# A change to a kernel

A Trainium2 kernel in raw Bass. Each change is traced through the code before it is run; then its result is given, and at the end why.

## The inputs

From the reference program:

~~~python
D_MODEL = 1024
BATCH = 1
SEQ = 1024
DEPTH = 2
GRID_W = 64
CTX_LEN = 256
N_EVEN = (DEPTH + 1) // 2
N_ODD = DEPTH // 2
EPS = 1e-6
ROPE_BASE = 10000.0
Q_BLOCK = 128
FFN_HIDDEN = ((8 * D_MODEL + 3 * 256 - 1) // (3 * 256)) * 256
HG_WIDTH = D_MODEL // 2
HG_HEAD_DIM = 128
HG_HEADS = HG_WIDTH // HG_HEAD_DIM
HG_CHUNK = 64
HY_WIDTH = D_MODEL - HG_WIDTH
HY_BANDS = 16
HY_EMB = 2 * HY_BANDS + 1
HY_FILTER_DIM = 64
HY_TARGET = 1e-2
HY_STEEP_PCT = 0.3
HY_GENTLE_PCT = 1.5
EVEN_IN = 5 * HG_WIDTH + 3 * HY_WIDTH
EVEN_OUT = HG_WIDTH + HY_WIDTH
DA_WIDTH = D_MODEL // 2
DA_HEAD_DIM = 64
DA_HEADS = DA_WIDTH // (2 * DA_HEAD_DIM)
DA_V_DIM = 2 * DA_HEAD_DIM
MLA_HEADS = 4
MLA_NOPE = 64
MLA_ROPE = 32
MLA_V = 128
MLA_Q_RANK = D_MODEL // 4
MLA_KV_RANK = D_MODEL // 8
ODD_IN = 3 * DA_WIDTH + MLA_Q_RANK + MLA_KV_RANK + MLA_ROPE
ODD_OUT = DA_HEADS * DA_V_DIM + MLA_HEADS * MLA_V
kernel_name = 'hybrid_hgrn2_hyena_diffattn_mla_dit'
~~~

The reference program's inputs, by name, type and shape:

~~~text
x: float32 [1, 1024, 1024]
c: float32 [1, 1024]
ctx: float32 [1, 256, 1024]
c_ctx: float32 [1024]
ada_w: float32 [2, 1024, 6144]
ada_b: float32 [2, 6144]
norm_mix_g: float32 [2, 1024]
norm_ffn_g: float32 [2, 1024]
ffn_w_gu: float32 [2, 1024, 5632]
ffn_w_down: float32 [2, 2816, 1024]
ev_w_in: float32 [1, 1024, 4096]
ev_w_out: float32 [1, 1024, 1024]
hg_lower_bound: float32 [1, 2, 512]
hg_out_norm_g: float32 [1, 128]
hy_short_w: float32 [1, 3, 1536]
hy_short_b: float32 [1, 1536]
hy_filt_w1: float32 [1, 33, 64]
hy_filt_b1: float32 [1, 64]
hy_filt_freq1: float32 [1, 64]
hy_filt_w2: float32 [1, 64, 64]
hy_filt_b2: float32 [1, 64]
hy_filt_freq2: float32 [1, 64]
hy_filt_w3: float32 [1, 64, 1024]
hy_skip: float32 [1, 512]
od_w_in: float32 [1, 1024, 1952]
od_w_out: float32 [1, 1024, 1024]
da_lambda: float32 [1, 4, 64]
da_subln_g: float32 [1, 128]
mla_q_norm_g: float32 [1, 256]
mla_w_uq: float32 [1, 256, 384]
mla_kv_norm_g: float32 [1, 128]
mla_w_ukv: float32 [1, 128, 768]
final_norm_g: float32 [1024]
~~~

## The kernel

This version passes the check below. Parts that the changes do not touch are left out, as marked.

~~~python
import math
from contextlib import ExitStack
import numpy as np
import concourse.bass as bass
from concourse import mybir
F32 = mybir.dt.float32
F32R = mybir.dt.float32r
ALU = mybir.AluOpType
ACT = mybir.ActivationFunctionType
AX = mybir.AxisListType
P = 128
D = 1024
KT = D // P
LAT, CTX = 1024, 256
TOK = LAT + CTX
NT = TOK // P
LT = LAT // P
# ... lines 18 to 26 left out
HW = 512
# ... lines 28 to 30 left out
LEVELS = 7
# ... lines 32 to 38 left out
V2_MIX, V2_FFN, V2_SW, V2_SB, V2_SKIP, V2_HG, V2_SUB, V2_QN, V2_KVN = 0, 16, 32, 68, 80, 84, 85, 86, 88
# ... lines 40 to 57 left out
def constants():
# ... lines 59 to 64 left out
    for L in (LAT, CTX):
        tt = np.linspace(0.0, 1.0, L, dtype=f)[:, None]
# ... lines 67 to 106 left out
    out["rope_da"] = np.ascontiguousarray(np.stack([np.tile(c, (2, 1)), np.tile(sn, (2, 1))], 1))
# ... lines 108 to 116 left out
class Steps:
    def __init__(self, eng, sem):
        self.eng, self.sem, self.base, self.k = eng, sem, 0, 0
    def done(self, ins):
        ins.then_inc(self.sem, 1)
        self.k += 1
    def settle(self):
        self.eng.wait_ge(self.sem, self.base + self.k)
    def link(self, ins):
        self.done(ins)
        self.settle()
    def enter(self, i, per):
        self.saved, self.per = self.base + self.k, per
        self.base, self.k = self.saved + i * per, 0
# ... lines 131 to 137 stand in the diff
            return ctx.enter_context(nc.semaphore(name))
        fence = ctx.enter_context(nc.sbuf_tensor("fence", [P, 212000 - 128], mybir.dt.uint8))
# ... lines 140 to 142 left out
        class Area:
            def __init__(self, at):
                self.at = at
            def __call__(self, name, shape, dt=F32):
                n = int(np.prod(shape[1:])) * size[dt]
                t = nc.alloc_sbuf_tensor_at(name, shape, dt, offset=self.at)
# ... lines 149 to 156 left out
        ident = keep("ident", [P, P])
        ones = keep("ones", [P, P])
        vc1 = keep("vc1", [P, V1_ROWS])
        vc2 = keep("vc2", [P, V2_ROWS])
# ... lines 161 to 164 left out
        lam = keep("lam", [P, 8])
# ... lines 166 to 171 left out
        ALL = ctx.enter_context(nc.psum_tensor("ALL", [P, 8 * 512], F32))
        PS = [ALL[:, b * 1536:(b + 1) * 1536] for b in range(2)]
        PM = ALL[:, 3072:4096]
# ... lines 175 to 182 left out
        def enter(eng, name):
            if BEFORE[name]:
                eng.wait_ge(phase_done, BEFORE[name])
# ... lines 186 to 192 stand in the diff
            "in0": slab_in(T["ev_w_in"][0]), "out0": slab_in(T["ev_w_out"][0]),
            "in1": slab_in(T["od_w_in"][0]), "out1": slab_in(T["od_w_out"][0]),
# ... lines 195 to 197 left out
        def sp_slab(sp, n, src, dst=None):
            b, use = n
            sp.wait_ge(w_ready[b], use)
            sp.dma_start(raw[b][:] if dst is None else dst(b), src).then_inc(raw_full[b], 16)
        def sp_linear(sp, name, src, slabs):
# ... lines 203 to 222 left out
        def pool_slab(pool, b, n, freed):
            pool.wait_ge(raw_full[b], 16 * (n + 1) if isinstance(n, int) else n * 16 + 16)
# ... lines 225 to 302 left out
        def norm_pairs(dve, name):
            z = NORMS.index(name)
            n = LAT if len(norm_chunks(name)) == 2 else TOK
            for p in range(NP):
# ... lines 307 to 309 left out
                dve.tensor_tensor(ntmp[p % 2][:, :n], square(2 * p)[:, :n], square(2 * p + 1)[:, :n], ALU.add).then_inc(s_pair, 1)
        def norm_act(act, st, name, split=True):
# ... lines 312 to 320 left out
            act.activation(nrs[:, :n], nrs[:, :n], ACT.Exp, scale=-0.5).then_inc(s_root, 1)
# ... lines 322 to 339 left out
        def norm_dve(dve, st, name):
# ... lines 341 to 345 left out
            def scale(k):
# ... lines 347 to 487 left out
        fspec = scratch["fspec"]
# ... lines 489 to 669 left out
        def in0_sp(sp):
            src = w_src["in0"]
# ... lines 672 to 699 left out
        def in0_dve(dve, st):
            enter(dve, "in0")
            with dve.Fori(0, A1) as i:
                st.enter(i, 4 * KT)
                for b in range(2):
                    dve.wait_ge(aw_full[b], i * 16 + (AW0 + 1) * 16)
                    dve.wait_ge(apart_used[b], i)
                    for k in range(KT):
                        for seg in range(2):
                            w, c, dst = aw1[b][:, k, :], csc[:, k, seg:seg + 1], apart[b][:, seg, :]
# ... lines 710 to 752 left out
        def mix_act(act, l, n):
            enter(act, f"mix{l}")
            with act.Fori(0, KT // 2) as i:
                for b in range(2):
                    act.wait_ge(m_full[b], 16 * (l * (KT // 2) + i + 1))
                    act.activation(AH[:, i * 2 + b, :n], mst[b][:, :n], ACT.Copy).then_inc(m_high[b], 1)
# ... lines 759 to 834 left out
        def ffn_act(act, l):
# ... lines 836 to 838 left out
            def up(g, par, u):
                for j in range(2):
# ... lines 841 to 845 left out
                    act.activation(HH[:, par * 2 + j, :n], hid[:, :n], ACT.Copy).then_inc(hh_there, 1)
# ... lines 847 to 853 left out
        def ffn_dve(dve, l):
# ... lines 855 to 867 left out
            def dn(u):
                for k in range(KT):
                    b = k % 2
                    dve.wait_ge(acc_full[b], u + k // 2 + 1)
                    gated_add(dve, PS[b], k, lambda seg: mod[:, l * 48 + 40 + k, seg:seg + 1], n).then_inc(acc_free[b], 1)
# ... lines 873 to 880 left out
                dve.wait_ge(acc_free[b], use + 6 * FG)
# ... lines 882 to 898 stand in the diff
        is_used = [sem(f"is_used{b}") for b in range(2)]
        spec_there = sem("spec_there")
# ... lines 901 to 919 stand in the diff
                sp.dma_start(fsl[b][:], fspec[LT + b]).then_inc(ds_full[b], 16)
            for n, (seg, th, kk) in enumerate(INV):
                b, use = n % 2, n // 2
                sp.wait_ge(spec_full[b], LT // 2 + 1) if use == 0 else sp.wait_ge(is_used[b], use)
# ... lines 924 to 964 stand in the diff
                dve.wait_ge(spec_full[b], use + 1)
                st.done(dve.tensor_tensor(ftmp[0][:], ur, fr, ALU.mult))
                st.done(dve.tensor_tensor(ftmp[1][:], ui, fi, ALU.mult))
                st.done(dve.tensor_tensor(ftmp[2][:], ur, fi, ALU.mult))
                st.link(dve.tensor_tensor(ftmp[3][:], ui, fr, ALU.mult))
                dve.sem_inc(spec_read[b], 1)
# ... lines 971 to 1029 stand in the diff
                pe.wait_ge(ds_full[b], use * 32 + 32)
                pe.wait_ge(spec_read[b], use)
                n = len(tts)
                for q in range(2):
                    for m, tt in enumerate(tts):
                        ins = pe.matmul(PS[b][:, q * 512:(q + 1) * 512], dslab[b][:, q, m, :], uTok[:, tt, :],
# ... lines 1036 to 1040 left out
            for b in range(CT):
                forward(b, LT // 2, range(LT, NT))
# ... lines 1043 to 1049 stand in the diff
                    pe.wait_ge(y_read, 1)
# ... lines 1051 to 1057 stand in the diff
                                        stop=(kk == count - 1 and q == 1), skip_group_check=True)
                st.link(ins) if kk == count - 1 else ins.then_inc(is_used[b], 1)
                if kk == count - 1:
                    pe.sem_inc(y_full, 1)
# ... lines 1062 to 1078 left out
        UPD = 3
# ... lines 1080 to 1084 left out
        GROUPS = [(d, list(zip(ORDER[d], ORDER[d][1:]))[g * UPD:(g + 1) * UPD])
                  for g in range((NT - 1) // UPD) for d in range(2)]
        NG = len(GROUPS)
# ... lines 1088 to 1100 left out
        def halves(ap, l):
            return ap.rearrange("p (n a h) -> p n a h", a=2, h=1 << l)
# ... lines 1103 to 1120 stand in the diff
            def load(dst, h, tile, full):
                sp.dma_start(dst, zT[of(h, 1, tile)]).then_inc(full, 16)
# ... lines 1123 to 1127 left out
            with sp.Fori(0, HEADS - 1) as i:
# ... lines 1129 to 1138 left out
                sp.dma_start(mixT[i], gtmp[:]).then_inc(mo_stored, 16)
            sp.wait_ge(mo_there, HEADS)
            sp.dma_start(mixT[HEADS - 1], gtmp[:]).then_inc(mo_stored, 16)
        def hgrn_act(act, st):
            enter(act, "hgrn")
            def turned(h, g):
                act.wait_ge(kd_turned, of(h, NG, g + 1))
                if g >= 2:
                    act.wait_ge(upd_full, of(h, NG, g - 1))
                act.activation(kdTok[g % 2][:].rearrange("p n c -> p (n c)"), KD_ACC, ACT.Copy).then_inc(kd_tok, 1)
            def start(h):
                act.wait_ge(gh_full, of(h, 32, 48))
                if h[1]:
                    act.wait_ge(gq_used, of(h, 1, 0))
                st.link(act.activation(gk[:], gz[:], ACT.Abs))
                st.link(act.activation(gk[:], gk[:], ACT.Exp, scale=-1.0))
                act.activation(gk[:], gk[:], ACT.Ln, bias=1.0).then_inc(softp, 1)
                act.wait_ge(log_there, of(h, 1, 1))
                act.activation(gk[:], gz[:], ACT.Exp, scale=-1.0).then_inc(k_there, 1)
                act.wait_ge(cum_there, of(h, 1, 1))
                st.done(act.activation(gdec[:, 0, :], gcum[:, 0, P - 1::P], ACT.Exp))
                st.done(act.activation(gdec[:, 1, :], gcum[:, 1, 0::P], ACT.Exp))
                st.settle()
            def body(h):
                for s in range(1, NS):
                    act.wait_ge(arg_there, of(h, NS, s if s == 1 else s + 1))
                    act.activation(garg[s % 2][:], garg[s % 2][:], ACT.Exp).then_inc(fac_there, 1)
                    if s == 1:
                        act.wait_ge(arg_there, of(h, NS, 2))
                        act.activation(glog[:], glog[:], ACT.Exp).then_inc(kdec_there, 1)
                        act.wait_ge(v_turned, of(h, 1, 1))
                        act.activation(vTok[:].rearrange("p n c -> p (n c)"), PS[1][:, 0:TOK], ACT.Copy).then_inc(v_tok, 1)
                    if s >= 3:
                        turned(h, s - 3)
                act.wait_ge(qk_there, of(h, NS, NS - 1))
                act.activation(garg[0][:], gcum[:], ACT.Exp).then_inc(qdec_there, 1)
                for g in range(NS - 3, NG):
                    turned(h, g)
                act.wait_ge(gg_full, of(h, 16, 16))
                act.activation(gg[:], gg[:], ACT.Silu).then_inc(gate_there, 1)
            def end(h):
                act.wait_ge(o_full, of(h, 1, 1))
                st.done(act.activation(gqe[0][:], PS[0][:, 0:TOK], ACT.Square))
                st.done(act.activation(gtmp[:], PS[0][:, 0:TOK], ACT.Copy))
                st.settle()
                act.sem_inc(osq_there, 1)
# ... lines 1185 to 1191 stand in the diff
            enter(pool, "hgrn")
            PER = 4 * LEVELS + 2
# ... lines 1194 to 1224 left out
        def hgrn_dve(dve, st):
# ... lines 1226 to 1231 left out
            def start(h):
                dve.wait_ge(softp, of(h, 1, 1))
                st.done(dve.scalar_tensor_tensor(glog[:], gz[:], 0.0, gk[:], ALU.min, ALU.subtract))
                st.link(dve.scalar_tensor_tensor(gz[:], gz[:], 0.0, gk[:], ALU.max, ALU.add))
                dve.sem_inc(log_there, 1)
                st.done(dve.tensor_tensor_scan(gcum[:, 0, :], keepm[:], glog[:, 0, :], 0.0, ALU.mult, ALU.add))
                st.link(dve.tensor_tensor_scan(gcum[:, 1, ::-1], keepm[:], glog[:, 1, ::-1], 0.0, ALU.mult, ALU.add))
                dve.sem_inc(cum_there, 1)
                dve.wait_ge(k_there, of(h, 1, 1))
                st.link(dve.tensor_tensor(gke[0][:], gk[:, 0, :], gk[:, 1, :], ALU.add))
                dve.sem_inc(qk_there, 1)
            def factors(h, s):
                l = s - 1
                dve.wait_ge(fac_there, of(h, LEVELS, s))
                if s >= 2:
                    dve.wait_ge(step_full, of(h, NS, s - 1))
# ... lines 1248 to 1254 left out
            def collect(h, s):
                mask = lmask[:, s, :].unsqueeze(1).broadcast_to([P, NT, P])
                dst = attn if s == 0 else gtmp
                dve.wait_ge(step_full, of(h, NS, s + 1))
                if s == 1:
                    dve.wait_ge(mo_stored, of(h, 16, 0))
# ... lines 1261 to 1265 left out
            def states(h, g):
                d, pairs = GROUPS[g]
                dve.wait_ge(upd_full, of(h, NG, g + 1))
# ... lines 1269 to 1272 left out
            def body(h):
                dve.wait_ge(gq_full, of(h, 16, 16))
                for s in range(1, NS):
                    factors(h, s)
                    if s == 1:
                        dve.wait_ge(kdec_there, of(h, 1, 1))
                        st.link(dve.tensor_tensor(glog[:], glog[:], gk[:], ALU.mult))
                        dve.sem_inc(kd_there, 1)
                    collect(h, s - 1)
                    if s >= 4:
                        states(h, s - 4)
                dve.wait_ge(qdec_there, of(h, 1, 1))
                for d in range(2):
                    st.done(dve.tensor_tensor(garg[0][:, d, :], garg[0][:, d, :], gq[:], ALU.mult))
                st.settle()
                dve.sem_inc(gq_used, 1)
                collect(h, NS - 1)
                for g in range(NS - 4, NG):
                    states(h, g)
                dve.sem_inc(state_there, 1)
            def end(h):
                dve.wait_ge(oroot, of(h, 1, 1))
                st.link(dve.tensor_tensor(gtmp[:], gtmp[:], groot[:], ALU.mult))
# ... lines 1296 to 1302 stand in the diff
            def step(h, s):
                pe.wait_ge(qk_there, of(h, NS, s + 1))
                if s == 1:
                    pe.wait_ge(v_tok, of(h, 1, 1))
                if s >= 2:
                    pe.wait_ge(step_read, of(h, NS, s - 1))
# ... lines 1309 to 1313 left out
            def turn(h, g):
                d, pairs = GROUPS[g]
                pe.wait_ge(kd_there, of(h, 1, 1))
                pe.wait_ge(kd_tok, of(h, NG, g))
# ... lines 1318 to 1320 left out
            def update(h, g):
                pe.wait_ge(kd_tok, of(h, NG, g + 1))
                pe.wait_ge(upd_read, of(h, NG, g))
# ... lines 1324 to 1355 left out
            pe.wait_ge(oss_full, HEADS)
            leave(pe)
        ta = Area(AREA)
        aq, ak, av = ta("aq", [P, TOK]), ta("ak", [P, TOK]), ta("av", [P, TOK])
        qr, kr = ta("qr", [P, LAT]), ta("kr", [P, TOK])
# ... lines 1361 to 1364 left out
        vtk = ta("vtk", [P, NT, P])
        od = ta("od", [P, LT, P])
        amo = ta("amo", [P, LAT])
        rope_da, rope_mla = ta("rope_da", [P, 2, LAT]), ta("rope_mla", [96, 2, LAT])
# ... lines 1369 to 1372 left out
        at_full, ah_full, ah_used = sem("at_full"), sem("ah_full"), sem("ah_used")
        rot_full, qk_rot, kctx_there = sem("rot_full"), sem("qk_rot"), sem("kctx_there")
        vt_full, vt_there = sem("vt_full"), sem("vt_there")
        s_full, s_max, p_done, pd_there, t_full, pt_ready, pv_full, o_read = (
            sem("s_full"), sem("s_max"), sem("p_done"), sem("pd_there"), sem("t_full"), sem("pt_ready"), sem("pv_full"), sem("o_read"))
        od_sq, od_root, od_there, od_turned, amo_stored = (
            sem("od_sq"), sem("od_root"), sem("od_there"), sem("od_turned"), sem("amo_stored"))
        lat_in, lat_sq, lat_ss, lat_root, kr_zero, kr_rot = (
            sem("lat_in"), sem("lat_sq"), sem("lat_ss"), sem("lat_root"), sem("kr_zero"), sem("kr_rot"))
        mq_full, mq_copied = sem("mq_full"), sem("mq_copied")
        N_TAB = 4
        DU, MU = 2 * LT, LT
        def attn_sp(sp):
            enter(sp, "attn")
            for k in range(2):
                sp.dma_start(cqn[:, k, :], zT[12 + k]).then_inc(lat_in, 16)
            sp.dma_start(ckvn[:], zT[14]).then_inc(lat_in, 16)
            for dst, name in ((rope_da, "rope_da"), (rope_mla, "rope_mla"), (rot_da, "rot_da"), (rot_mla, "rot_mla")):
                sp.dma_start(dst[:], T[name]).then_inc(at_full, 16)
            sp.wait_ge(kr_zero, 1)
            sp.dma_start(krr[64:96, :], zT[15][64:96, :]).then_inc(lat_in, 16)
            with sp.Fori(0, 4) as h:
                sp.wait_ge(qk_rot, h * 2)
                sp.wait_ge(kctx_there, h)
                sp.wait_ge(vt_full, h)
                sp.dma_start(aq[:], zT[h]).then_inc(ah_full, 16)
                sp.dma_start(ak[:], zT[h + 4]).then_inc(ah_full, 16)
# ... lines 1400 to 1406 stand in the diff
        OUT = slice(7 * 512, 7 * 512 + P)
        def tiles_pe(pe, sb, tb, J, parts):
            for i in range(LT + 2):
                if i < LT:
                    pe.wait_ge(p_done, sb + i * J)
                    for j in range(J):
                        lo, hi = parts[j]
                        chunks = FULL_CHUNKS if j == 0 else [(256, 512), (768, 512), (0, 256)]
                        for at, w in chunks:
                            if j and at == 0:
                                pe.wait_ge(s_max, sb + i * J + 1)
                            ins = pe.matmul(ALL[:, j * TOK + at:j * TOK + at + w], qr[lo:hi, i * P:(i + 1) * P],
                                            kr[lo:hi, at:at + w], start=True, stop=True, skip_group_check=True)
# ... lines 1420 to 1439 left out
        def tiles_act(act, sb, tb, J, scale):
            for i in range(LT + 1):
                for j in range(J):
                    if i < LT:
                        act.wait_ge(s_full, sb + (i + 1) * J)
                        act.wait_ge(s_max, sb + (i * J + j + 1))
                        act.wait_ge(pd_there, tb + i)
                        act.activation(prob[j][:], ALL[:, j * TOK:(j + 1) * TOK], ACT.Exp, bias=amax[:, 2 + j:3 + j],
                                       scale=scale, accum_out=rsum[:, i * J + j:i * J + j + 1]).then_inc(p_done, 1)
                if i >= 1:
                    t = i - 1
                    for m, (s0, n, col) in enumerate(TURN):
                        act.wait_ge(t_full, tb * 3 + (t * 3 + m + 1))
                        if t >= 2:
                            act.wait_ge(pv_full, tb + t - 1)
                        act.activation(probT[t % 2][:, s0 * P:(s0 + n) * P], ALL[:, col:col + n * P],
                                       ACT.Copy).then_inc(pt_ready, 1)
        def tiles_dve(dve, st, sb, tb, J, scale):
            for i in range(LT + 2):
                if 1 <= i <= LT:
# ... lines 1460 to 1466 left out
                    if J == 2:
                        st.done(ins)
                        c1 = slice(t * J + 1, t * J + 2)
# ... lines 1470 to 1472 left out
                if i < LT:
                    for j in range(J):
# ... lines 1475 to 1477 left out
                        dve.tensor_scalar(amax[:, 2 + j:3 + j], amax[:, j:j + 1], -scale, None, ALU.mult).then_inc(s_max, 1)
                if i >= 2:
                    t = i - 2
                    dve.wait_ge(pv_full, tb + t + 1)
                    dve.tensor_copy(od[:, t, :], ALL[:, OUT]).then_inc(o_read, 1)
            dve.wait_ge(o_read, tb + LT)
        def tile_steps(J):
            return LT * (1 + J) + (2 * LT if J == 2 else 0)
        def attn_pe(pe, st):
# ... lines 1487 to 1494 left out
            for at, w in LAT_CHUNKS:
# ... lines 1496 to 1521 stand in the diff
                ins.then_inc(mq_full, 1)
# ... lines 1523 to 1542 stand in the diff
            enter(act, "attn")
            for k, dst in enumerate((pd[0], pd[1], probT[0])):
                act.wait_ge(lat_in, 64)
                act.activation(dst[:], cqn[:, k, :] if k < 2 else ckvn[:], ACT.Square).then_inc(lat_sq, 1)
            act.wait_ge(lat_ss, 1)
            st.done(act.activation(prob[0][:], PS[0][:, 0:TOK], ACT.Ln, bias=eps_col[:, 0:1], scale=1.0 / 256))
            st.link(act.activation(prob[1][:], PS[1][:, 0:TOK], ACT.Ln, bias=eps_col[:, 0:1], scale=1.0 / 128))
            for b in range(2):
# ... lines 1551 to 1586 stand in the diff
            st.done(dve.tensor_tensor(arot[:acc.shape[0], 0:LAT], acc, tab[:, 1, :], ALU.mult))
            st.link(dve.tensor_tensor(dst, src, tab[:, 0, :], ALU.mult))
            return dve.tensor_tensor(dst, dst, arot[:acc.shape[0], 0:LAT], ALU.add)
        def attn_dve(dve, st):
# ... lines 1591 to 1595 left out
            for k in range(2):
                st.done(dve.scalar_tensor_tensor(cqn[:, k, :], cqn[:, k, :], vc2[:, V2_QN + k:V2_QN + k + 1], prob[0][:],
                                                 ALU.mult, ALU.mult))
            st.link(dve.scalar_tensor_tensor(ckvn[:], ckvn[:], vc2[:, V2_KVN:V2_KVN + 1], prob[1][:], ALU.mult, ALU.mult))
            dve.wait_ge(kr_rot, 1)
# ... lines 1601 to 1633 stand in the diff
        xo_there = [sem(f"xo_there{b}") for b in range(2)]
        out_stored = [sem(f"out_stored{b}") for b in range(2)]
        out_rows = out.rearrange("a (t p) d -> (a t) p d", p=P)
        def final_dve(dve, st):
# ... lines 1638 to 1640 left out
            with dve.Fori(0, LT // 2) as i:
                st.enter(i, 2)
                for b in range(2):
                    cols = bass.ds(i * (2 * P) + b * P, P)
# ... lines 1645 to 1659 left out
        def final_act(act, st):
            norm_act(act, st, "final", split=False)
            with act.Fori(0, LT // 2) as i:
                for b in range(2):
                    act.wait_ge(tile_turned[b], NT // 2 + i + 1)
                    act.wait_ge(out_stored[b], i * 16)
                    act.activation(xrow[b][:], PS[b][:, 0:D], ACT.Copy).then_inc(tile_read[b], 1)
# ... lines 1667 to 1761 left out
def kernel(**inputs):
# ... lines 1763 to 1774 left out
    scratch = {n: nc.dram_tensor(n + "_dram", s, _mybir.dt.float32, kind="Internal").ap() for n, s in SCRATCH.items()}
# ... lines 1776 to 1778 left out
~~~

## The check

Each version is built for the chip and then run in the instruction-level simulator with its race detector on. The run must end, and the outputs must be finite and agree with the reference within bounds. A version can fail by a data race, a semaphore race, a deadlock, NaN or inf, wrong values, a read of memory that it has not written, or a refusal by the build. The simulator fills memory that was never written with NaN and refuses most reads of bytes that still belong to an earlier tile. The race detector takes semaphore waits and drains, with what follows from them, as order. Queue order serves between TensorE's matmuls and transposes, except in the row-tile case below; on another engine it does not order a compute instruction's write after an earlier compute instruction's read, whatever the distance. It also counts as data races, when nothing orders them, two engines on one PSUM bank and 32-partition quadrant, reads included; two matmuls from different row tiles of one tiling mode into one bank and quadrant; and two Pool instructions in which different Q7 cores both read or both write the same 16 partitions, the cores being counted from each operand's start partition. A wait on an engine's compute instruction covers its earlier compute instructions. Most reads of SBUF or PSUM bytes last written under another tensor's name are refused, padding included.

## Change 1, to the kernel above

~~~diff
--- before.py
+++ after.py
@@ -131,7 +131,7 @@
     def leave(self, n):
         assert self.k == self.per, (self.k, self.per)
         self.base, self.k = self.saved + n * self.per, 0
-SCRATCH = {"fspec": (NT, P, 2, HW), "zT": (32, P, TOK), "mixT": (KT, P, TOK), "uT": (4, P, TOK + 4)}
+SCRATCH = {"fspec": (NT, P, 2, HW), "zT": (32, P, TOK), "mixT": (KT, P, TOK)}
 def build(nc, T, out, scratch):
     with ExitStack() as ctx:
         def sem(name):
@@ -186,7 +186,6 @@
         def leave(eng, last=None):
             eng.sem_inc(phase_done, 1)
         zT, mixT = scratch["zT"], scratch["mixT"]
-        uT_s = scratch["uT"]
         def slab_in(w, k_rows=D):
             return w.rearrange("(k p) n -> p k n", p=P)
         w_src = {
@@ -882,17 +881,15 @@
             leave(dve)
         PADW = TOK + 4
         ha = Area(AREA)
-        zp = [ha(f"zp{j}", [P, PADW]) for j in range(3)]
-        cv = [ha(f"cv{j}", [P, PADW]) for j in range(3)]
-        UTOK_AT = ha.at
+        Z = ha("Z", [P, 5, PADW])
+        U = ha("U", [P, 4, PADW])
         uTok = ha("uTok", [P, NT, HW])
         Y = ha("Y", [P, 2, NT, HW])
         dslab = [ha(f"dslab{b}", [P, 2, LT, P]) for b in range(2)]
         fsl = [ha(f"fsl{b}", [P, 2, HW]) for b in range(2)]
         ftmp = [ha(f"ftmp{j}", [P, HW]) for j in range(4)]
-        yT = nc.alloc_sbuf_tensor_at("yT", [P, 4, TOK], F32, offset=UTOK_AT)
         hz_full, hz_used = sem("hz_full"), sem("hz_used")
-        u_there, u_turned, u_stored, utok_there = sem("u_there"), sem("u_turned"), sem("u_stored"), sem("utok_there")
+        u_there, u_turned, utok_there = sem("u_there"), sem("u_turned"), sem("utok_there")
         ds_full = [sem(f"ds_full{b}") for b in range(2)]
         spec_full = [sem(f"spec_full{b}") for b in range(2)]
         spec_read = [sem(f"spec_read{b}") for b in range(2)]
@@ -901,19 +898,27 @@
         y_full, y_read = sem("y_full"), sem("y_read")
         fo_there, fo_stored = sem("fo_there"), sem("fo_stored")
         SEGS = ((0, 1, LAT), (LAT, LAT + 3, CTX))
+        WINDOWS = ((512, 0, 1), (512, 512, 513), (CTX, LAT, LAT + 3))
         INV = [("lat", th, kk) for th in range(2) for kk in range(LT)] + [("ctx", 0, kk) for kk in range(CT)]
+        def result(n, c):
+            S, w = n % 2, WINDOWS[n][0]
+            return PS[S][:, c * 512:c * 512 + w] if c < 3 else PM[:, S * 512:S * 512 + w]
         def hyena_sp(sp):
             enter(sp, "hyena")
-            with sp.Fori(0, 4) as c:
-                sp.wait_ge(hz_used, c)
+            for c in range(4):
+                if c >= 2:
+                    sp.wait_ge(hz_used, c - 1)
                 for j, tile in ((0, 24), (1, 28)):
                     for t0, p0, w in SEGS:
-                        sp.dma_start(zp[j][:, p0:p0 + w], zT[c + tile][:, t0:t0 + w]).then_inc(hz_full, 16)
+                        sp.dma_start(Z[:, c % 2 * 2 + j, p0:p0 + w], zT[c + tile][:, t0:t0 + w]).then_inc(hz_full, 16)
             with sp.Fori(0, LT // 2) as i:
                 for b in range(2):
                     sp.wait_ge(spec_read[b], i)
                     sp.dma_start(dslab[b][:].rearrange("p q k c -> p q (k c)"), T["dft_lat"][i * 2 + b]).then_inc(ds_full[b], 16)
                     sp.dma_start(fsl[b][:], fspec[i * 2 + b]).then_inc(ds_full[b], 16)
+                sp.wait_ge(hz_used, i + 4)
+                for t0, p0, w in SEGS:
+                    sp.dma_start(Z[:, 0, p0:p0 + w], zT[i + 20][:, t0:t0 + w]).then_inc(hz_full, 16)
             for b in range(CT):
                 sp.wait_ge(spec_read[b], LT // 2)
                 sp.dma_start(dslab[b][:, :, 0:CT, :].rearrange("p q k c -> p q (k c)"), T["dft_ctx"][b]).then_inc(ds_full[b], 16)
@@ -924,41 +929,32 @@
                 w = min(512, LAT if seg == "lat" else CTX)
                 flat = dslab[b][:].rearrange("p q k c -> p (q k c)")[:, 0:2 * w].rearrange("p (q w) -> p q w", q=2)
                 sp.dma_start(flat, T["inv_" + seg][th, kk]).then_inc(ds_full[b], 16)
-            sp.wait_ge(u_turned, 4)
-            sp.wait_ge(u_stored, 64)
-            with sp.Fori(0, 4) as c:
-                sp.wait_ge(hz_used, c + 4)
-                for t0, p0, w in SEGS:
-                    sp.dma_start(zp[2][:, p0:p0 + w], zT[c + 20][:, t0:t0 + w]).then_inc(hz_full, 16)
-                sp.dma_start(cv[2][:], uT_s[c]).then_inc(hz_full, 16)
-        def zero_pads(dve, st, bufs):
-            for t in bufs:
-                for c0, c1 in ((0, 1), (LAT + 1, LAT + 3), (PADW - 1, PADW)):
-                    st.done(dve.memset(t[:, c0:c1], 0.0))
+        def zero_pads(dve, st):
+            for c0, c1 in ((0, 1), (LAT + 1, LAT + 3), (PADW - 1, PADW)):
+                st.done(dve.memset(Z[:, 0:4, c0:c1], 0.0))
             st.settle()
         def short_conv(dve, st, dst, src, tile):
             inner = slice(1, PADW - 1)
             def col(tap):
-                return vc2[:, V2_SW + tap * 12 + tile:V2_SW + tap * 12 + tile + 1] if isinstance(tile, int) else \
-                    vc2[:, bass.ds(tile + (V2_SW + tap * 12), 1)]
+                return vc2[:, bass.ds(tile + (V2_SW + tap * 12), 1)]
             bias = vc2[:, bass.ds(tile + V2_SB, 1)]
             st.link(dve.tensor_scalar(dst[:, inner], src[:, inner], col(1), bias, ALU.mult, ALU.add))
             st.link(dve.scalar_tensor_tensor(dst[:, inner], src[:, 0:PADW - 2], col(0), dst[:, inner], ALU.mult, ALU.add))
             st.link(dve.scalar_tensor_tensor(dst[:, inner], src[:, 2:PADW], col(2), dst[:, inner], ALU.mult, ALU.add))
         def hyena_dve(dve, st):
             enter(dve, "hyena")
-            zero_pads(dve, st, zp + cv[2:])
-            with dve.Fori(0, 4) as c:
-                st.enter(c, 7)
-                dve.wait_ge(hz_full, c * 64 + 64)
-                short_conv(dve, st, cv[0], zp[0], c + 4)
-                short_conv(dve, st, cv[1], zp[1], c + 8)
-                dve.sem_inc(hz_used, 1)
-                dve.wait_ge(u_turned, c)
-                dve.wait_ge(u_stored, c * 16)
-                st.link(dve.tensor_tensor(cv[2][:, 1:PADW - 1], cv[0][:, 1:PADW - 1], cv[1][:, 1:PADW - 1], ALU.mult))
-                dve.sem_inc(u_there, 1)
-                st.leave(4)
+            zero_pads(dve, st)
+            with dve.Fori(0, 2) as i:
+                st.enter(i, 2 * 7)
+                for b in range(2):
+                    c = i * 2 + b
+                    dve.wait_ge(hz_full, i * 128 + (b * 64 + 64))
+                    short_conv(dve, st, U[:, c, :], Z[:, b * 2, :], c + 4)
+                    short_conv(dve, st, Z[:, 4, :], Z[:, b * 2 + 1, :], c + 8)
+                    dve.sem_inc(hz_used, 1)
+                    st.link(dve.tensor_tensor(U[:, c, 1:PADW - 1], U[:, c, 1:PADW - 1], Z[:, 4, 1:PADW - 1], ALU.mult))
+                    dve.sem_inc(u_there, 1)
+                st.leave(2)
             def spectrum(b, use, kk):
                 ur, ui = PS[b][:, 0:512], PS[b][:, 512:1024]
                 fr, fi = fsl[b][:, 0, :], fsl[b][:, 1, :]
@@ -971,59 +967,45 @@
                 st.done(dve.tensor_tensor(Y[:, 0, kk, :], ftmp[0][:], ftmp[1][:], ALU.add))
                 st.link(dve.tensor_tensor(Y[:, 1, kk, :], ftmp[2][:], ftmp[3][:], ALU.subtract))
             with dve.Fori(0, LT // 2) as i:
-                st.enter(i, 12)
+                st.enter(i, 12 + 3)
                 for b in range(2):
                     spectrum(b, i, i * 2 + b)
+                dve.wait_ge(hz_full, i * 32 + (256 + 32))
+                short_conv(dve, st, Z[:, i + 1, :], Z[:, 0, :], i + 0)
+                dve.sem_inc(hz_used, 1)
                 st.leave(LT // 2)
             for b in range(CT):
                 spectrum(b, LT // 2, LT + b)
             dve.sem_inc(spec_there, 1)
-            dve.wait_ge(y_read, 3)
-            with dve.Fori(0, 4) as c:
-                st.enter(c, 7)
-                dve.wait_ge(hz_full, c * 48 + (4 * 64 + 48))
-                short_conv(dve, st, cv[0], zp[2], c)
-                for t0, p0, w in SEGS:
-                    st.done(dve.scalar_tensor_tensor(cv[2][:, p0:p0 + w], cv[2][:, p0:p0 + w], vc2[:, bass.ds(c + V2_SKIP, 1)],
-                                                     yT[:, c, t0:t0 + w], ALU.mult, ALU.add))
+            for n, (w, t0, p0) in enumerate(WINDOWS):
+                dve.wait_ge(y_full, n + 1)
+                for c in range(4):
+                    st.done(dve.scalar_tensor_tensor(U[:, c, p0:p0 + w], U[:, c, p0:p0 + w],
+                                                     vc2[:, V2_SKIP + c:V2_SKIP + c + 1], result(n, c), ALU.mult, ALU.add))
                 st.settle()
-                dve.wait_ge(fo_stored, c * 16)
-                for t0, p0, w in SEGS:
-                    st.done(dve.tensor_tensor(cv[1][:, t0:t0 + w], cv[2][:, p0:p0 + w], cv[0][:, p0:p0 + w], ALU.mult))
-                st.settle()
+                dve.sem_inc(y_read, 1)
+                st.link(dve.tensor_tensor(U[:, :, p0:p0 + w], U[:, :, p0:p0 + w], Z[:, 1:5, p0:p0 + w], ALU.mult))
                 dve.sem_inc(fo_there, 1)
-                dve.sem_inc(hz_used, 1)
-                st.leave(4)
             leave(dve)
         def hyena_act(act, st):
             enter(act, "hyena")
             with act.Fori(0, 4) as c:
-                act.wait_ge(u_there, c + 1)
-                act.dma_start(uT_s[c], cv[2][:]).then_inc(u_stored, 16)
                 act.wait_ge(u_turned, c + 1)
                 act.activation(uTok[:, :, bass.ds(c * P, P)], PS[0][:, 0:TOK].rearrange("p (t c) -> p t c", c=P),
                                ACT.Copy).then_inc(utok_there, 1)
-            for n, (w, t0) in enumerate(((512, 0), (512, 512), (CTX, LAT))):
-                act.wait_ge(y_full, n + 1)
-                S = n % 2
-                for c in range(4):
-                    src = PS[S][:, c * 512:c * 512 + w] if c < 3 else PM[:, S * 512:S * 512 + w]
-                    st.done(act.activation(yT[:, c, t0:t0 + w], src, ACT.Copy))
-                st.settle()
-                act.sem_inc(y_read, 1)
-            with act.Fori(0, 4) as c:
-                act.wait_ge(fo_there, c + 1)
-                act.dma_start(mixT[c + 4], cv[1][:, 0:TOK]).then_inc(fo_stored, 16)
-            act.wait_ge(fo_stored, 64)
+            for n, (w, t0, p0) in enumerate(WINDOWS):
+                act.wait_ge(fo_there, n + 1)
+                act.dma_start(mixT[4:8].rearrange("k p t -> p k t")[:, :, t0:t0 + w], U[:, :, p0:p0 + w]).then_inc(fo_stored, 16)
+            act.wait_ge(fo_stored, 16 * len(WINDOWS))
             leave(act)
         def hyena_pe(pe, st):
             enter(pe, "hyena")
-            with pe.Fori(0, 4) as c:
+            for c in range(4):
                 pe.wait_ge(u_there, c + 1)
                 pe.wait_ge(utok_there, c)
                 for tt in range(NT):
                     at = tt * P + (1 if tt < LT else 3)
-                    ins = pe.transpose(PS[0][:, tt * P:(tt + 1) * P], cv[2][:, at:at + P], ident[:])
+                    ins = pe.transpose(PS[0][:, tt * P:(tt + 1) * P], U[:, c, at:at + P], ident[:])
                 ins.then_inc(u_turned, 1)
             pe.wait_ge(utok_there, 4)
             def forward(b, use, tts):
@@ -1043,7 +1025,7 @@
             pe.wait_ge(spec_there, 1)
             for n, (seg, th, kk) in enumerate(INV):
                 b, use = n % 2, n // 2
-                S = th
+                window = th if seg == "lat" else 2
                 w = min(512, LAT if seg == "lat" else CTX)
                 count = LT if seg == "lat" else CT
                 if seg == "ctx" and kk == 0:
@@ -1051,7 +1033,7 @@
                 pe.wait_ge(ds_full[b], 32 * (LT // 2 + 1) + 16 * (use + 1))
                 flat = dslab[b][:].rearrange("p q k c -> p (q k c)")
                 for c in range(4):
-                    acc = PS[S][:, c * 512:c * 512 + w] if c < 3 else PM[:, S * 512:S * 512 + w]
+                    acc = result(window, c)
                     for q in range(2):
                         ins = pe.matmul(acc, Y[:, q, kk + (0 if seg == "lat" else LT), c * P:(c + 1) * P],
                                         flat[:, q * w:(q + 1) * w], start=(kk == 0 and q == 0),
@@ -1103,18 +1085,15 @@
         HEADS = 4
         def of(h, per, c):
             return h[0] * per + (h[1] * per + c)
-        def each_head(eng, st, start, body, end, steps):
-            start((0, 0))
+        def heads_in_turn(eng, st, body, seam, steps):
             with eng.Fori(0, HEADS - 1) as i:
                 if st:
                     st.enter(i, steps)
                 body((i, 0))
-                start((i, 1))
-                end((i, 0))
+                seam((i, 0), (i, 1))
                 if st:
                     st.leave(HEADS - 1)
             body((0, HEADS - 1))
-            end((0, HEADS - 1))
         def hgrn_sp(sp):
             enter(sp, "hgrn")
             sp.dma_start(lmask[:], T["levelmask"]).then_inc(gh_full, 16)
@@ -1185,7 +1164,12 @@
                 act.wait_ge(oss_full, of(h, 1, 1))
                 st.link(act.activation(groot[:], PS[1][:, 0:TOK], ACT.Ln, bias=eps_col[:, 0:1], scale=1.0 / P))
                 act.activation(groot[:], groot[:], ACT.Exp, scale=-0.5).then_inc(oroot, 1)
-            each_head(act, st, start, body, end, 7)
+            def seam(h, following):
+                start(following)
+                end(h)
+            start((0, 0))
+            heads_in_turn(act, st, body, seam, 7)
+            end((0, HEADS - 1))
             act.wait_ge(mo_stored, 16 * HEADS)
             leave(act)
         def hgrn_pool(pool):
@@ -1296,7 +1280,12 @@
                 dve.wait_ge(gate_there, of(h, 1, 1))
                 st.link(dve.scalar_tensor_tensor(gtmp[:], gtmp[:], vc2[:, V2_HG:V2_HG + 1], gg[:], ALU.mult, ALU.mult))
                 dve.sem_inc(mo_there, 1)
-            each_head(dve, st, start, body, end, 5 + 3 * LEVELS + 1 + 1 + 2 * LEVELS + 2 + NG * UPD + 2)
+            def seam(h, following):
+                start(following)
+                end(h)
+            start((0, 0))
+            heads_in_turn(dve, st, body, seam, 5 + 3 * LEVELS + 1 + 1 + 2 * LEVELS + 2 + NG * UPD + 2)
+            end((0, HEADS - 1))
             leave(dve)
         def hgrn_pe(pe, st):
             enter(pe, "hgrn")
@@ -1400,7 +1389,7 @@
                 sp.dma_start(av[:], zT[h + 8]).then_inc(ah_full, 16)
             uq = T["mla_w_uq"][0].rearrange("(k p) n -> p k n", p=P)
             with sp.Fori(0, 4) as h:
-                sp.wait_ge(ah_used, h + 4)
+                sp.wait_ge(vt_full, h + 4)
                 sp.dma_start(wuq[:], uq[:, :, bass.ds(h * 96, 96)]).then_inc(ah_full, 16)
                 sp.dma_start(wukv[:], T["mla_w_ukv"][0][:, bass.ds(h * 192, 192)]).then_inc(ah_full, 16)
         TURN = [(0, 4, 5 * 512), (4, 4, 6 * 512), (8, 2, 7 * 512 + P)]
@@ -1496,26 +1485,35 @@
                 ins = pe.matmul(PM[:96, at:at + w], rot_mla[:], krr[:, at:at + w], start=True, stop=True)
             ins.then_inc(kr_rot, 1)
             pe.wait_ge(lat_root, 1)
-            with pe.Fori(0, 4) as h:
-                pe.wait_ge(ah_used, h)
-                pe.wait_ge(ah_full, h * 48 + 48)
+            def rotation(h):
+                pe.wait_ge(ah_full, of(h, 48, 48))
                 for j, src in ((0, aq), (1, ak)):
                     for at, w in LAT_CHUNKS:
                         ins = pe.matmul(PS[j][:, at:at + w], rot_da[:], src[:, at:at + w], start=True, stop=True)
                     ins.then_inc(rot_full, 1)
-                pe.wait_ge(qk_rot, h * 2 + 2)
+            def values(h):
+                pe.wait_ge(qk_rot, of(h, 2, 2))
                 for s in range(NT):
                     ins = pe.transpose(PS[1][:, s * P:(s + 1) * P], av[:, s * P:(s + 1) * P], ident[:])
                 ins.then_inc(vt_full, 1)
-                pe.wait_ge(vt_there, h + 1)
-                tiles_pe(pe, h * DU, h * LT, 2, ((0, 64), (64, P)))
-                pe.wait_ge(od_there, h + 1)
+            def turn_result(h):
+                pe.wait_ge(od_there, of(h, 1, 1))
                 for tt in range(LT):
-                    ins = pe.transpose(PS[1][:, tt * P:(tt + 1) * P], od[:, tt, :], ident[:])
+                    ins = pe.transpose(PM[:, tt * P:(tt + 1) * P], od[:, tt, :], ident[:])
                 ins.then_inc(od_turned, 1)
-            with pe.Fori(0, 4) as h:
-                pe.wait_ge(ah_used, h + 4)
-                pe.wait_ge(ah_full, h * 32 + (4 * 48 + 32))
+            def body(h):
+                pe.wait_ge(vt_there, of(h, 1, 1))
+                pe.wait_ge(ah_used, of(h, 1, 0))
+                tiles_pe(pe, of(h, DU, 0), of(h, LT, 0), 2, ((0, 64), (64, P)))
+            def seam(h, following):
+                rotation(following)
+                turn_result(h)
+                values(following)
+            rotation((0, 0))
+            values((0, 0))
+            heads_in_turn(pe, None, body, seam, 0)
+            def latent_queries(h):
+                pe.wait_ge(ah_full, of(h, 32, 4 * 48 + 32))
                 for at, w in LAT_CHUNKS:
                     for k in range(2):
                         ins = pe.matmul(PS[0][:96, at:at + w], wuq[:, k, :], cqn[:, k, at:at + w], start=(k == 0), stop=(k == 1))
@@ -1523,20 +1521,26 @@
                 for at, w in FULL_CHUNKS:
                     ins = pe.matmul(PS[1][:64, at:at + w], wukv[:, 0:64], ckvn[:, at:at + w], start=True, stop=True)
                 ins.then_inc(mq_full, 1)
-                pe.wait_ge(mq_copied, h * 2 + 2)
+            def latent_rest(h):
+                pe.wait_ge(mq_copied, of(h, 2, 2))
                 for at, w in LAT_CHUNKS:
                     ins = pe.matmul(PS[0][:96, at:at + w], rot_mla[:], aq[:96, at:at + w], start=True, stop=True)
                 ins.then_inc(rot_full, 1)
                 for s in range(NT):
                     ins = pe.matmul(PS[1][:, s * P:(s + 1) * P], ckvn[:, s * P:(s + 1) * P], wukv[:, 64:192], start=True, stop=True)
                 ins.then_inc(vt_full, 1)
-                pe.wait_ge(qk_rot, h + 9)
-                pe.wait_ge(vt_there, h + 5)
-                tiles_pe(pe, h * MU + 4 * DU, h * LT + 4 * LT, 1, ((0, 96),))
-                pe.wait_ge(od_there, h + 5)
-                for tt in range(LT):
-                    ins = pe.transpose(PS[1][:, tt * P:(tt + 1) * P], od[:, tt, :], ident[:])
-                ins.then_inc(od_turned, 1)
+            def latent_body(h):
+                pe.wait_ge(qk_rot, of(h, 1, 9))
+                pe.wait_ge(vt_there, of(h, 1, 5))
+                pe.wait_ge(ah_used, of(h, 1, 4))
+                tiles_pe(pe, of(h, MU, 4 * DU), of(h, LT, 4 * LT), 1, ((0, 96),))
+            def latent_seam(h, following):
+                latent_queries(following)
+                turn_result((h[0], h[1] + HEADS))
+                latent_rest(following)
+            latent_seam((0, -1), (0, 0))
+            heads_in_turn(pe, None, latent_body, latent_seam, 0)
+            turn_result((0, 2 * HEADS - 1))
             pe.wait_ge(od_turned, 8)
             leave(pe)
         def attn_act(act, st):
@@ -1551,36 +1555,48 @@
                 st.done(act.activation(prob[b][:], prob[b][:], ACT.Exp, scale=-0.5))
             st.settle()
             act.sem_inc(lat_root, 1)
-            with act.Fori(0, 4) as h:
-                st.enter(h, 1)
-                act.wait_ge(ah_full, h * 48 + 48)
+            def context_keys(h):
+                act.wait_ge(ah_full, of(h, 48, 48))
                 act.activation(kr[:, LAT:], ak[:, LAT:], ACT.Copy).then_inc(kctx_there, 1)
-                act.wait_ge(vt_full, h + 1)
+            def values(h):
+                act.wait_ge(vt_full, of(h, 1, 1))
                 act.activation(vtk[:].rearrange("p n c -> p (n c)"), PS[1][:, 0:TOK], ACT.Copy).then_inc(vt_there, 1)
-                tiles_act(act, h * DU, h * LT, 2, 64 ** -0.5)
-                act.wait_ge(od_sq, h + 1)
+            def result(h, scale):
+                act.wait_ge(od_turned, of(h, 1, 1))
+                act.wait_ge(amo_stored, of(h, 16, 0))
+                st.link(act.activation(amo[:], PM, ACT.Copy, scale=scale))
+                act.sem_inc(ah_used, 1)
+                act.dma_start(mixT[of(h, 1, 0)][:, 0:LAT], amo[:]).then_inc(amo_stored, 16)
+            def subln(h):
+                act.wait_ge(od_sq, of(h, 1, 1))
                 act.activation(ass[:], ass[:], ACT.Sqrt, bias=eps_col[:, 0:1], scale=1.0 / P).then_inc(od_root, 1)
-                act.wait_ge(od_turned, h + 1)
-                act.wait_ge(amo_stored, h * 16)
-                st.link(act.activation(amo[:], PS[1][:, 0:LAT], ACT.Copy, scale=lam[:, 6:7]))
-                act.sem_inc(ah_used, 1)
-                act.dma_start(mixT[h][:, 0:LAT], amo[:]).then_inc(amo_stored, 16)
-                st.leave(4)
-            with act.Fori(0, 4) as h:
-                st.enter(h, 1)
-                act.wait_ge(mq_full, h * 2 + 1)
+            def body(h):
+                tiles_act(act, of(h, DU, 0), of(h, LT, 0), 2, 64 ** -0.5)
+            def seam(h, following):
+                context_keys(following)
+                subln(h)
+                result(h, lam[:, 6:7])
+                values(following)
+            context_keys((0, 0))
+            values((0, 0))
+            heads_in_turn(act, st, body, seam, 1)
+            def latent_queries(h):
+                act.wait_ge(mq_full, of(h, 2, 1))
                 act.activation(aq[:96, 0:LAT], PS[0][:96, 0:LAT], ACT.Copy).then_inc(mq_copied, 1)
-                act.wait_ge(mq_full, h * 2 + 2)
+                act.wait_ge(mq_full, of(h, 2, 2))
                 act.activation(kr[:64, :], PS[1][:64, 0:TOK], ACT.Copy).then_inc(mq_copied, 1)
-                act.wait_ge(vt_full, h + 5)
-                act.activation(vtk[:].rearrange("p n c -> p (n c)"), PS[1][:, 0:TOK], ACT.Copy).then_inc(vt_there, 1)
-                tiles_act(act, h * MU + 4 * DU, h * LT + 4 * LT, 1, 96 ** -0.5)
-                act.wait_ge(od_turned, h + 5)
-                act.wait_ge(amo_stored, h * 16 + 64)
-                st.link(act.activation(amo[:], PS[1][:, 0:LAT], ACT.Copy))
-                act.sem_inc(ah_used, 1)
-                act.dma_start(mixT[h + 4][:, 0:LAT], amo[:]).then_inc(amo_stored, 16)
-                st.leave(4)
+            def latent_body(h):
+                tiles_act(act, of(h, MU, 4 * DU), of(h, LT, 4 * LT), 1, 96 ** -0.5)
+            def latent_seam(h, following):
+                latent_queries(following)
+                result((h[0], h[1] + HEADS), 1.0)
+                values((following[0], following[1] + HEADS))
+            subln((0, HEADS - 1))
+            latent_queries((0, 0))
+            result((0, HEADS - 1), lam[:, 6:7])
+            values((0, HEADS))
+            heads_in_turn(act, st, latent_body, latent_seam, 1)
+            result((0, 2 * HEADS - 1), 1.0)
             act.wait_ge(amo_stored, 128)
             leave(act)
         def rotate(dve, st, dst, src, acc, tab):
@@ -1601,33 +1617,45 @@
             st.done(dve.tensor_tensor(arot[64:96, 0:LAT], PM[64:96, :], rope_mla[64:96, 1, :], ALU.mult))
             st.link(dve.tensor_tensor(krr[64:96, 0:LAT], krr[64:96, 0:LAT], rope_mla[64:96, 0, :], ALU.mult))
             st.link(dve.tensor_tensor(krr[64:96, 0:LAT], krr[64:96, 0:LAT], arot[64:96, 0:LAT], ALU.add))
-            with dve.Fori(0, 4) as h:
-                st.enter(h, 2 * 2 + tile_steps(2) + 4)
-                for j, (dst, src) in enumerate(((qr[:], aq), (kr[:, 0:LAT], ak))):
-                    dve.wait_ge(rot_full, h * 2 + j + 1)
-                    rotate(dve, st, dst, src[:, 0:LAT], PS[j][:, 0:LAT], rope_da).then_inc(qk_rot, 1)
-                    dve.wait_ge(qk_rot, h * 2 + j + 1)
-                dve.wait_ge(kctx_there, h + 1)
-                tiles_dve(dve, st, h * DU, h * LT, 2, 64 ** -0.5)
+            def rotation(h, j):
+                dst, src = ((qr[:], aq), (kr[:, 0:LAT], ak))[j]
+                dve.wait_ge(rot_full, of(h, 2, j + 1))
+                rotate(dve, st, dst, src[:, 0:LAT], PS[j][:, 0:LAT], rope_da).then_inc(qk_rot, 1)
+                dve.wait_ge(qk_rot, of(h, 2, j + 1))
+            def squares(h):
                 flat = od[:].rearrange("p t c -> p (t c)")
                 st.link(dve.tensor_tensor(arot[:, 0:LAT], flat, flat, ALU.mult))
                 st.link(dve.tensor_reduce(ass[:], arot[:, 0:LAT].rearrange("p (t c) -> p t c", c=P), AX.X, ALU.add))
                 dve.sem_inc(od_sq, 1)
-                dve.wait_ge(od_root, h + 1)
+            def subln(h):
+                dve.wait_ge(od_root, of(h, 1, 1))
                 st.link(dve.reciprocal(ass[:], ass[:]))
                 st.link(dve.tensor_tensor(od[:], od[:], ass[:].unsqueeze(2).broadcast_to([P, LT, P]), ALU.mult))
                 dve.sem_inc(od_there, 1)
-                st.leave(4)
-            with dve.Fori(0, 4) as h:
-                st.enter(h, 1 + 2 + tile_steps(1))
-                dve.wait_ge(mq_copied, h * 2 + 2)
+            def body(h):
+                dve.wait_ge(kctx_there, of(h, 1, 1))
+                tiles_dve(dve, st, of(h, DU, 0), of(h, LT, 0), 2, 64 ** -0.5)
+            def seam(h, following):
+                squares(h)
+                rotation(following, 0)
+                subln(h)
+                rotation(following, 1)
+            for j in range(2):
+                rotation((0, 0), j)
+            heads_in_turn(dve, st, body, seam, 2 * 2 + tile_steps(2) + 4)
+            squares((0, HEADS - 1))
+            subln((0, HEADS - 1))
+            def latent_rotation(h):
+                dve.wait_ge(mq_copied, of(h, 2, 2))
                 st.link(dve.tensor_copy(kr[64:96, :], krr[64:96, :]))
-                dve.wait_ge(rot_full, h + 9)
+                dve.wait_ge(rot_full, of(h, 1, 9))
                 rotate(dve, st, qr[:96, :], aq[:96, 0:LAT], PS[0][:96, 0:LAT], rope_mla).then_inc(qk_rot, 1)
-                dve.wait_ge(qk_rot, h + 9)
-                tiles_dve(dve, st, h * MU + 4 * DU, h * LT + 4 * LT, 1, 96 ** -0.5)
+                dve.wait_ge(qk_rot, of(h, 1, 9))
+            def latent_body(h):
+                tiles_dve(dve, st, of(h, MU, 4 * DU), of(h, LT, 4 * LT), 1, 96 ** -0.5)
                 dve.sem_inc(od_there, 1)
-                st.leave(4)
+            latent_rotation((0, 0))
+            heads_in_turn(dve, st, latent_body, lambda h, following: latent_rotation(following), 1 + 2 + tile_steps(1))
             leave(dve)
         xo = [nc.alloc_sbuf_tensor_at(f"xo{b}", [P, KT, P], F32, offset=AREA + b * 4096) for b in range(2)]
         xrow = [nc.alloc_sbuf_tensor_at(f"xrow{b}", [P, D], F32, offset=AREA + 8192 + b * 4096) for b in range(2)]
~~~

### Trace

1. Hunks in order.
   - `SCRATCH` loses `uT`, and `uT_s` goes with it.
   - Hyena buffers become `Z` [P,5,1284] and `U` [P,4,1284]. `yT` and `u_stored` go.
   - `hyena_sp`: the channel loop is unrolled, loading `Z[:, c % 2 * 2 + j]`. `hz_full` takes four DMAs per channel, and the wait on `hz_used` is now only for `c >= 2`. Gate loads move into the spectrum loop.
   - `zero_pads` covers Z slots 0 to 3. `hyena_dve` works two channels per trip, puts the gate convolution in the spectrum loop, and reads results from PSUM directly.
   - `hyena_act`: only the uTok copies and three stores remain. `hyena_pe`: transposes read `U`, and the accumulator comes from `result`.
   - `each_head` becomes `heads_in_turn` with a seam.
   - Attention: SP waits on `vt_full`, `turn_result` uses PM, and heads are overlapped on PE, ACT and DVE.

2. Space. Z and U add nine rows of 1284*4 = 5136 B where there were six, a growth of 15408 B before padding. `AREA` is in left-out lines, so the total cannot be formed.

3. Pads. `zero_pads` clears columns 0, 1025 to 1026 and 1283 of slots 0 to 3. Slot 4 and U get no memset. Are unwritten columns read? `short_conv` writes `inner` = 1..1282 whole, and the product reads `1:PADW - 1`. Transposes read from 1 (tiles 0 to 7) and from 1027 (tile 8) up to 1282, and the stores read up to 1027+256 = 1283 exclusive. All of that is written. Gate convolutions read slot 0 with its pads, and slot 0 only receives DMA inside the segments. Closed.

4. First loads, run by hand. SP c=0: four DMAs into slots 0 and 1, each `.then_inc(hz_full, 16)`. SP c=1: `if c >= 2` is false, so four more DMAs go at once into slots 2 and 3, on the same `hz_full`. Eight DMAs may be in flight, worth 128. c=2 waits `hz_used` 1, and c=3 waits 2.
   - DVE i=0, b=0 executes `dve.wait_ge(hz_full, i * 128 + (b * 64 + 64))`, that is 64, then reads `Z[:, 0, :]`.
   - Which increments can make 64? Question: does anything force those of c=0 to be first? SP has no wait between the two groups. Both are on the SP queue, but the Trainium skill's "DMA: Bandwidth & Descriptors" states that completion is not FIFO per issuing engine, and that with two DMAs in flight on one semaphore a later one's increments can fill the earlier one's count. Three DMAs of c=0 plus one of c=1 give 64 while a segment of slot 0 or 1 is still landing.
   - Old code: `sp.wait_ge(hz_used, c)` let c=1 start only after DVE had passed 64. At each wait the target was the whole outstanding total, so the question did not arise. The removed wait was that guard. The suspicion holds.

5. Middle and last trips of that loop. At c=1, DVE waits 128. Once `hz_used` is 1, SP may already have issued c=2, so 192 can be outstanding against a target of 128: the same ambiguity. At c=2, target 192 with c=3 possibly outstanding: again. At c=3, target 256 equals everything issued, because the gate load waits `hz_used` at 4, which comes after it. That one is clean.

6. Gate loads. SP at i waits `hz_used` i+4, loads two segments (32), and DVE waits `i * 32 + (256 + 32)`. i=0: 288, one group outstanding. i=3: SP waits 7, DVE waits 384. Each group finishes before the next starts. Slot 0 is overwritten only after the previous convolution's `st.link`. Destinations `Z[:, i + 1, :]` are slots 1 to 4, whose first-phase readers are settled earlier on DVE. SP reaches this wait after both slab loads of trip i, which `spectrum` needs, so there is no cycle. Step count is 12+3. Closed.

7. Results. Window 0 uses S=0 (banks 0 to 2 and 6), window 1 uses S=1 (3 to 5 and 7), window 2 uses S=0 again. PE waits `y_read` 1 before window 2, and DVE increments it after `st.settle()` behind its PSUM reads. Windows 0 and 1 share no bank. U's transposes are long over, since `utok_there` 4 precedes the spectra. Stores wait `fo_there` n+1 after a link, and the only `fo_stored` wait is the full 48.

8. Attention, DA heads. At the seam PE runs `rotation(following)` into banks 0,1 and 3,4 after the last product, which waited for the probability copies. `turn_result` writes PM after `od_there`, itself after the last `o_read`. `values` writes PS[1] after `qk_rot` covers both rotations. The next body waits `ah_used`, of(h,1,0): h=0 gives 0, h=1 gives 1, set after ACT's linked PM read. PM is guarded.

9. `ah_full`. SP at h=1 waits `qk_rot` 2, `kctx_there` 1 and `vt_full` 1; each of those follows consumption of the full 48. The latent loads wait `vt_full` 4, then 5, which follow the previous head's matmuls, so their groups are not mixed either. This contrasts with step 4.

10. Latent heads. `latent_seam((0, -1), (0, 0))` turns head 3: of((0,3),1,1) = 4, matching the four DA `od_there`. The body waits `qk_rot` 9, `vt_there` 5 and `ah_used` 4. ACT's order is `subln`, queries, result, values; DVE's `subln` depends only on `od_root`, which comes before it, so no cycle appears. Steps: one ACT link per trip, and 1+2+tile_steps(1) on DVE. Closed.

11. Weighing. The one fault found is step 4: `hz_full` at 64 can be met by increments of either channel's DMAs, as can 128 and 192. It is met at the start of hyena, before attention. Its consequence would be a read of Z while its load is landing, but the named form is a wait that different increments can meet, so a semaphore race is the forecast. A data race report on Z is the nearest alternative. The step-4 ambiguity is in program structure, on every run, unless the simulator takes one queue's DMA completions as ordered, which the skill does not support.

Verdict before the run: it fails with a semaphore race (chance of passing: 12 in 100).

### Result

The version failed with a semaphore race.

~~~text
SemaphoreRace: DVE (I-11587) waits for semaphore $170 hz_full >= 64, which can be met by SP (I-364) (incremented it to 16), SP (I-365) (incremented it to 32), SP (I-366) (incremented it to 48), SP (I-367) (incremented it to 64) and also by SP (I-368) (incremented it to 80), SP (I-369) (incremented it to 96), SP (I-370) (incremented it to 112), SP (I-371) (incremented it to 128): on hardware the wait may pass after either.
~~~

## Trying a fix

Step 4 found this fault. The wait at hz_full >= 64 is DVE's first; I-364 to I-367 (16 to 64) are channel 0's four loads, I-368 to I-371 (80 to 128) channel 1's, issued because `if c >= 2` skips their wait. Each slot pair needs its own semaphore.

~~~diff
--- before.py
+++ after.py
@@ -889,5 +889,5 @@
         fsl = [ha(f"fsl{b}", [P, 2, HW]) for b in range(2)]
         ftmp = [ha(f"ftmp{j}", [P, HW]) for j in range(4)]
-        hz_full, hz_used = sem("hz_full"), sem("hz_used")
+        hz_full, hz_used = [sem(f"hz_full{b}") for b in range(2)], sem("hz_used")
         u_there, u_turned, utok_there = sem("u_there"), sem("u_turned"), sem("utok_there")
         ds_full = [sem(f"ds_full{b}") for b in range(2)]
@@ -911,5 +911,5 @@
                 for j, tile in ((0, 24), (1, 28)):
                     for t0, p0, w in SEGS:
-                        sp.dma_start(Z[:, c % 2 * 2 + j, p0:p0 + w], zT[c + tile][:, t0:t0 + w]).then_inc(hz_full, 16)
+                        sp.dma_start(Z[:, c % 2 * 2 + j, p0:p0 + w], zT[c + tile][:, t0:t0 + w]).then_inc(hz_full[c % 2], 16)
             with sp.Fori(0, LT // 2) as i:
                 for b in range(2):
@@ -919,5 +919,5 @@
                 sp.wait_ge(hz_used, i + 4)
                 for t0, p0, w in SEGS:
-                    sp.dma_start(Z[:, 0, p0:p0 + w], zT[i + 20][:, t0:t0 + w]).then_inc(hz_full, 16)
+                    sp.dma_start(Z[:, 0, p0:p0 + w], zT[i + 20][:, t0:t0 + w]).then_inc(hz_full[0], 16)
             for b in range(CT):
                 sp.wait_ge(spec_read[b], LT // 2)
@@ -949,5 +949,5 @@
                 for b in range(2):
                     c = i * 2 + b
-                    dve.wait_ge(hz_full, i * 128 + (b * 64 + 64))
+                    dve.wait_ge(hz_full[b], i * 64 + 64)
                     short_conv(dve, st, U[:, c, :], Z[:, b * 2, :], c + 4)
                     short_conv(dve, st, Z[:, 4, :], Z[:, b * 2 + 1, :], c + 8)
@@ -971,5 +971,5 @@
                 for b in range(2):
                     spectrum(b, i, i * 2 + b)
-                dve.wait_ge(hz_full, i * 32 + (256 + 32))
+                dve.wait_ge(hz_full[0], i * 32 + (128 + 32))
                 short_conv(dve, st, Z[:, i + 1, :], Z[:, 0, :], i + 0)
                 dve.sem_inc(hz_used, 1)
~~~

Channels 0 and 2 count 64 and 128 on the first semaphore, 1 and 3 on the second. Channel c + 2 is issued only after `hz_used` shows c's wait passed, so each target is everything outstanding. Gate loads go on from 128 to 256 behind `hz_used` 4 to 7. One semaphore is added where the change dropped `u_stored`; step counts and space stay. The remaining risk is a fault in the reordered attention that this one hid; its printed waits recount clean. Chance of passing: 83 in 100.

The patched version passed the check.

The run confirms the cause and the counts, 64 and 128 per parity and 160 to 256 for the gate loads; it says nothing of a chip, as the patched version was not run on one. The patch cures the fault and gives up nothing: channel 1 still loads beside channel 0, with no wait added. The reordered attention passed in the same run, and the printed code shows no other place to mend.

## Why change 1 failed

The deciding rule is in the Trainium skill's "DMA: Bandwidth & Descriptors": completion is not FIFO per issuing engine, and two DMAs in flight on one semaphore can fill each other's count. Before the change `sp.wait_ge(hz_used, c)` held channel c until DVE had consumed channel c-1. A chip would be exposed too: `short_conv` could read Z while its load is still landing. This kernel was not run on a chip.

The trace in hindsight. Step 4 decided it: it set c=0 and c=1 in flight together against the target 64, and named the removed wait as the guard.

Recounted and standing: 192 possible against 128 in step 5, 256 as a clean total for c=3, 288 and 384 in step 6, 15408 B in step 2, and 48 for `fo_stored` in step 7.

Step 11's doubt, whether the checker takes one queue's DMA completions as ordered, is settled for two DMAs in flight on one semaphore: it does not. Step 2 left the space total open because `AREA` is in left-out lines. The failing version was built and reached the race check, and the patched version, with the same buffers, passed. The closures of steps 3 and 6 to 10 agree with that simulator pass.

To carry over. When a load loop is changed to prefetch one round ahead, compare each wait's target with everything issued on that semaphore by then. If a later round's DMAs can be in flight together with those that a wait counts, give each buffer in flight its own semaphore, make the wait count every load in flight, or hold the later round back behind a wait.
